# A change to a kernel

A Trainium2 kernel in raw Bass. Each change is traced through the code before it is run; then its result is given, and at the end why.

## The inputs

From the reference program:

~~~python
D_MODEL = 1024
BATCH = 1
SEQ = 512
DEPTH = 2
HEAD_DIM = 64
A_HEADS = 8
A_KV_HEADS = 2
B_GROUPS = ((128, 1), (512, 4), (2048, 16))
B_HEADS_PER_GROUP = 4
B_HEADS = len(B_GROUPS) * B_HEADS_PER_GROUP
GRID_W = 64
ROPE_THETA = 10000.0
Q_BLOCK = 128
N_EXPERTS = 16
N_GROUPS = 4
EXPERTS_PER_GROUP = N_EXPERTS // N_GROUPS
TOP_K = 2
D_EXPERT = 256
LN_EPS = 1e-5
RMS_EPS = 1e-6
DN_ALPHA = (2.0 * DEPTH) ** 0.25
DN_BETA = (8.0 * DEPTH) ** -0.25
A_Q = A_HEADS * HEAD_DIM
A_KV = A_KV_HEADS * HEAD_DIM
B_W = B_HEADS * HEAD_DIM
B_OUT = B_HEADS_PER_GROUP * HEAD_DIM
N_IN = A_Q + 2 * A_KV + 3 * B_W + 2 * D_MODEL
IN_SPLITS = (A_Q, A_Q + A_KV, A_Q + 2 * A_KV, A_Q + 2 * A_KV + B_W,
             A_Q + 2 * A_KV + 2 * B_W, A_Q + 2 * A_KV + 3 * B_W)
EPS = 1e-6
D_FF = 4 * D_MODEL
N_EVEN = (DEPTH + 1) // 2
N_ODD = DEPTH // 2
CHUNK = 128
BLOCK_Q = 128
REL_BUCKETS = 32
REL_MAX_DIST = 128
N_BIAS_HEADS = 8
SSD_D_INNER = D_MODEL
SSD_HEAD_DIM = 64
SSD_GROUPS = 4
def setup_inputs(seed=0):
    out = dict(first_inputs(seed))
    for name, value in second_inputs(seed + 1).items():
        if name != "x":
            out[name + "_2"] = value
    return out
def setup_inputs(seed=0):
    import zlib
    import numpy as np
    out = dict(_drawn_inputs(seed))
    spreads = {}
    factors = {'b_ada': 3.191,
     'q_norm_g': 8.0,
     'k_norm_g': 21.918,
     'router_bias': 2.669,
     'e_conv_b_2': 5.899,
     'e_D_2': 16.072,
     'o_sinks_2': 8.0}
    for name, (base, spread) in spreads.items():
        noise = np.random.default_rng([zlib.crc32(name.encode()), seed]).standard_normal(out[name].shape)
        drawn = base * np.exp(spread * noise) if base else spread * noise
        out[name] = jnp.asarray(drawn.astype(out[name].dtype))
    for name, factor in factors.items():
        out[name] = (out[name] * factor).astype(out[name].dtype)
    return out
~~~

## The kernel

This version passes the check below. Parts that the changes do not touch are left out, as marked.

~~~python
import itertools
import math
from contextlib import ExitStack, contextmanager
import numpy as np
import concourse.bass as bass
from concourse import mybir
F32 = mybir.dt.float32
F32R = mybir.dt.float32r
ALU = mybir.AluOpType
ACT = mybir.ActivationFunctionType
AX = mybir.AxisListType.X
P = 128
S = 512
NT = S // P
D = 1024
KD = D // P
DEPTH = 2
HD = 64
A_HEADS, A_KV = 8, 2
B_HEADS = 12
BG = 4
REACH = 64
CLS = 4
N_EXP, EPG, D_EXP = 16, 4, 256
SIDE = 128
BLOCKS = (2 * S + N_EXP * (P - 1)) // P
# ... lines 27 to 29 left out
LN_EPS, RMS_EPS = 1e-5, 1e-6
HALF = 2048
C_GATE, C_QKD, C_VD = 3072, 768, 2304
SSD_HEADS, SSD_GROUPS, SSD_STATE = 16, 4, 128
RET_HEADS, RET_V = 4, 256
BIAS_W = 640
BIAS_AT = 147456
# ... lines 37 to 39 left out
def fresh(name):
    return f"{name}_{next(_serial)}"
def on_chip(nc, name, shape, dtype=F32, side=None, line=LINE):
    return nc.sbuf_tensor(name, shape, dtype, side=side, align_bytes=line if 4 * math.prod(shape[1:]) >= 512 else 32)
# ... lines 44 to 51 left out
def stage(nc, names):
    nc.reset_free_semaphores(sorted(nc.free_semaphores))
    with ExitStack() as c:
        sems = [c.enter_context(nc.semaphore(fresh(n))) for n in names.split()]
        with nc.Block() as block:
            yield (block, *sems)
        nums = sorted(s.num for s in sems)
        assert nums == list(range(nums[0], nums[-1] + 1))
        nc.multi_engine_barrier(nc.engines, sems_to_clear=range(nums[0], nums[-1] + 1))
def bcast(ap, axis, n):
    u = ap.unsqueeze(axis)
    return u.to_broadcast([n if i == axis else d for i, d in enumerate(u.shape)])
def chain(pe, out, lhs, rhs, ks, first=True, last=True):
    for i, k in enumerate(ks):
        mm = pe.matmul(out, lhs(k), rhs(k), start=first and i == 0, stop=last and i == len(ks) - 1)
    return mm
def chain3(pe, out, lhs, rhs, ks, first=True, last=True):
# ... lines 69 to 74 left out
def warm_up(k, pe, bank, n=12):
    for _ in range(n):
        pe.matmul(k.ps[:, bank, 0:P], k.ident[:], k.ident[:], start=True, stop=True)
class Weights:
    NAMES = "half0_landed half1_landed high_done low_done half_read"
    def __init__(self, k, sems):
        self.k = k
        self.landed, (self.high, self.low, self.read) = sems[0:2], sems[2:5]
# ... lines 83 to 117 left out
def pair_of(nc, c, name, shape, side=None):
    return tuple(c.enter_context(on_chip(nc, fresh(name + e), shape, F32R, side=side, line=2 * LINE)) for e in ("_hi", "_lo"))
def constants():
# ... lines 121 to 124 left out
    row, col = (tok // 64).astype(f), (tok % 64).astype(f)
# ... lines 126 to 130 left out
    band = np.zeros((P, 3, 2, 2, 256), f)
# ... lines 132 to 138 left out
    cls = np.zeros((P, 2, BG, P), f)
# ... lines 140 to 155 left out
    hot = np.zeros((33, BIAS_W), f)
# ... lines 157 to 174 left out
class Core:
    def __init__(self, nc, c, A, K):
        self.nc, self.A, self.K = nc, A, K
        sb = lambda n, s: c.enter_context(on_chip(nc, fresh(n), s, F32))
        self.mod = sb("mod", [P, 48])
        self.cond = sb("cond", [P, 2, KD])
        self.parts = tuple(c.enter_context(on_chip(nc, n, [P, 2, HALF], F32R, line=4 * LINE)) for n in ("w_hi", "w_lo"))
        self.x = sb("x_res", [P, NT, D])
        self.ring = sb("ring", [P, 2, HALF])
        self.ident = sb("ident_sb", [P, P])
        self.ps = c.enter_context(nc.psum_tensor("ps", [P, 8, 512], F32))
        self.sums = nc.dram_tensor("mod_sums", [2, P, 32 * P], F32, kind="Internal").ap()
        self.sums_2 = nc.dram_tensor("mod_sums_2", [2 * DEPTH, P, 24 * P], F32, kind="Internal").ap()
        self.row_moves = [c.enter_context(nc.semaphore(n)) for n in ("rows_scattered", "rows_got0", "rows_got1", "rows_got2", "rows_got3")]
        self.ahead = [c.enter_context(nc.semaphore(n)) for n in ("ahead0_landed", "ahead1_landed")]
        self.ahead_n = 48 * DEPTH
        self.first_units = c.enter_context(nc.semaphore("first_units"))
        self.bias_moved = c.enter_context(nc.semaphore("bias_moved"))
        self.x_moved = c.enter_context(nc.semaphore("x_moved"))
        self.slots_x = nc.dram_tensor("slots_x", [BLOCKS * P, D], F32, kind="Internal").ap()
        self.slots_y = nc.dram_tensor("slots_y", [BLOCKS * P, D], F32, kind="Internal").ap()
        self.scratch = nc.dram_tensor("scratch", [4 * S * D], F32, kind="Internal").ap()
# ... lines 197 to 199 left out
    def load_ahead(self, sp, pairs):
        for i, (dst, src) in enumerate(pairs):
            sp.dma_start(dst, src).then_inc(self.ahead[i], 16)
    def first_halves(self, w, c0, n=512, kt=KD, feature=False):
        raw = lambda i, a, b: self.ring[:, i, 0:a * b].rearrange("p (k n) -> p k n", k=a)
        if feature:
            return [(raw(i, KD, 256), w[:, :, c0 + 256 * i:c0 + 256 * (i + 1)]) for i in range(2)]
        return [(raw(i, kt // 2, n), w[:, kt // 2 * i:kt // 2 * (i + 1), c0:c0 + n]) for i in range(2)]
def split_products(pe, W, u, i, outs, weight, other, ks, weight_left, first=True, last=True):
# ... lines 209 to 217 left out
def feature_unit(k, pe, W, hT, u, b, before=None):
# ... lines 219 to 221 left out
        wv = [W.part(a, i, KD, 256) for a in range(2)]
        split_products(pe, W, u, i, [k.ps[:, 4 * b + 2 * i + m, :] for m in range(2)], lambda a, m, q: wv[a][:, q, m * P:(m + 1) * P],
                       lambda a, m, q: hT[a][:, q, :], range(KD), True).then_inc(W.read, 1)
def token_unit(k, pe, W, hT, u, b, n, kt=KD, before=None):
    for i in range(2):
        if before is not None:
            before(i)
        wv = [W.part(a, i, kt // 2, n) for a in range(2)]
# ... lines 230 to 274 stand in the diff
        @block.tensor
        def _(pe):
            pe.wait_ge(bias_in, 32)
            pe.wait_ge(neg_done, 1)
# ... lines 279 to 305 stand in the diff
    def __init__(self, k, c, sems, which, width):
        self.k, self.which, self.width = k, which, width
        self.landed, (self.sum, self.step) = sems[0:2], sems[2:4]
        self.slots = c.enter_context(on_chip(k.nc, fresh("cols_slots"), [P, 2, KD, width], F32))
        self.acc = c.enter_context(on_chip(k.nc, fresh("cols_acc"), [P, self.COUNT * width], F32))
    def start(self, dve):
        dve.nop().then_inc(self.sum, 2)
    def load(self, sp, s, i, src):
        sp.wait_ge(self.sum, s + 1)
        sp.dma_start(self.slots[:, i], src).then_inc(self.landed[i], 16)
    def work(self, dve, s, i, round_, at):
        V, slot, acc, cond = self.k.nc.vector, self.slots[:, i], self.acc[:, bass.ds(at, self.width)], self.k.cond[:, self.which, :]
        dve.wait_ge(self.landed[i], 16 * round_ + 16)
        V.tensor_scalar(acc, slot[:, 0, :], cond[:, 0:1], None, ALU.mult).then_inc(self.step, 1)
# ... lines 320 to 323 left out
class Handover:
    NAMES = ("row_landed rows_made row_out tile_done y_out half_sq y_sum y_root x_added x_sq x_root in_made turned high_out low_out "
             "gate_out hand_step")
    def __init__(self, k, c, sems, y, out, xn, junk, sums=None, gains=None, rows=None, whole=False, late_rows=None):
        sb = lambda name, s: c.enter_context(on_chip(k.nc, fresh(name), s, F32))
        self.k, self.y, self.out, self.xn, self.junk, self.sums, self.gains, self.whole = k, y, out, xn, junk, sums, gains, whole
# ... lines 330 to 333 left out
            self.raw, self.scale, self.shift = rows or (sb("braw", [6, 512]), sb("scale_row", [P, D]), sb("shift_row", [P, D]))
            self.ones = sb("ones_m", [P, P])
        (self.row_landed, self.rows_made, self.row_out, self.tile_done, self.y_out, self.half_sq, self.y_sum, self.y_root, self.x_added,
         self.x_sq, self.x_root, self.in_made, self.turned, self.high_out, self.low_out, self.gate_out, self.step) = sems
        self.started = 1 if out is None else 2
    def pair(self, t):
        ps = self.k.ps
# ... lines 341 to 345 left out
    def load(self, sp, sums, b, gains):
        if sums is not None:
            sp.dma_start(self.sums, sums).then_inc(self.row_landed, 16)
# ... lines 349 to 351 left out
    def start(self, dve):
        self.k.nc.vector.memset(self.eps[:], RMS_EPS).then_inc(self.step, 1)
        if self.out is not None:
            self.k.nc.vector.memset(self.ones[:], 1.0).then_inc(self.step, 1)
    def row(self, pe, r, bank):
# ... lines 357 to 364 left out
        for r, bank in zip((4, 5), self.gate_banks()):
            mm = self.row(pe, r, bank)
        mm.then_inc(self.rows_made, 1)
    def shift_out(self, act, b0):
        act.wait_ge(self.rows_made, 1)
        self.k.nc.scalar.copy(self.shift[:].rearrange("p (b n) -> p b n", b=2), self.k.ps[:, b0:b0 + 2, :]).then_inc(self.row_out, 1)
    def scale_out(self, dve, b0):
        dve.wait_ge(self.rows_made, 1)
        halves = lambda ap: ap.rearrange("p (b n) -> p b n", b=2)
        self.k.nc.vector.scalar_tensor_tensor(halves(self.scale[:]), self.k.ps[:, b0 + 2:b0 + 4, :], 1.0, halves(self.gains[:, 0, :]),
                                              ALU.add, ALU.mult).then_inc(self.row_out, 1)
# ... lines 376 to 410 left out
    def high(self, act, t):
        act.wait_ge(self.turned, t + 1)
        self.k.nc.scalar.copy(self.four(self.out[0][:, :, t * P:(t + 1) * P]), self.pair(t).rearrange("p b (q n) -> p b q n", n=P)).then_inc(self.high_out, 1)
# ... lines 414 to 423 left out
        V, y, x = self.k.nc.vector, self.y[:, t, :], self.k.x[:, t, :]
# ... lines 425 to 428 left out
    def modulate(self, dve, t, link):
        V, xn = self.k.nc.vector, self.xn[:, t % 2, :]
# ... lines 431 to 451 left out
def by_tile(k, pe, W, u, hand, src, kt):
    half = kt // 2
# ... lines 454 to 518 left out
    link = Link(dve, hand.step)
    link.n = hand.started
# ... lines 521 to 560 left out
class Heads:
    NAMES = "start_done gated sq_made ms_made rooted y_made turned high_out low_out head_step"
    def __init__(self, k, c, sems, src, out, nh, before=None, after=None, column=None, row=None, squares=None):
        sb = lambda name, s: c.enter_context(on_chip(k.nc, fresh(name), s, F32))
        self.k, self.src, self.out, self.nh, self.before, self.after, self.column, self.row = k, src, out, nh, before, after, column, row
        self.sq = sb("head_squares", [P, 2, D]) if squares is None else squares
# ... lines 567 to 569 left out
        self.link = None
# ... lines 571 to 574 left out
    def start(self, dve):
        self.link = Link(dve, self.step)
        self.k.nc.vector.memset(self.eps[:], RMS_EPS).then_inc(self.start_done, 1)
# ... lines 578 to 597 left out
        V, y, m = self.k.nc.vector, self.src[:, t, :], self.ms[:, t, :]
# ... lines 599 to 603 left out
        ins = V.tensor_tensor(self.per_head(y), self.per_head(y), bcast(m, 2, D // self.nh), ALU.mult)
# ... lines 605 to 617 left out
    def high(self, act, t):
        act.wait_ge(self.turned, t + 1)
        dst = self.out[0][:, :, t * P:(t + 1) * P]
        if self.column is None:
            ins = self.k.nc.scalar.copy(dst, self.turned_view(t))
        else:
            ins = self.k.nc.scalar.activation(dst, self.turned_view(t), ACT.Copy, scale=self.column)
        ins.then_inc(self.high_out, 1)
    def low(self, dve, t):
        dve.wait_ge(self.high_out, t + 1)
        V, cols = self.k.nc.vector, slice(t * P, (t + 1) * P)
# ... lines 629 to 633 left out
def norm_projection(k, w, y, first, heads, ahead, next_ahead, hand_of=None):
    nc = k.nc
    half = KD // 2
    with ExitStack() as c:
# ... lines 638 to 641 left out
        H = Heads(k, c, sems[5:15], out=out, **heads)
        y_done, row_in = sems[15:17]
        hand, mod = hand_of(c, sems[17:]) if hand_of is not None else (None, None)
        row = None
        if hand is not None:
            y_done = hand.y_out
            row = c.enter_context(on_chip(nc, fresh("norm_row"), [P, D], F32))
# ... lines 649 to 755 left out
        def _(sp):
            W.came_ahead(sp, ahead)
            sp.wait_ge(W.low, 4)
            k.load_ahead(sp, next_ahead)
        @block.scalar
        def _(act):
            W.split_high(act, 0, 0, 16)
            for q in range(4):
                act.wait_ge(t_done, q + 1)
                nc.scalar.copy(soT[0][:, q, :], k.ps[:, q, :]).then_inc(s_high, 1)
            W.split_high(act, 0, 1, 16)
            hand.shift_out(act, 4)
            hand_over_on_scalar(k, act, hand, ahead + 16)
# ... lines 769 to 809 left out
class SidePieces:
    NAMES = "piece0_landed piece1_landed piece2_landed piece3_landed sum0_stored sum1_stored piece_used piece_step"
    WIDTH, ROWS = 512, 2
    EACH = KD // ROWS
    def __init__(self, k, c, sems, which, src, dst, slots=4):
        self.n = slots
        self.k, self.which, self.src, self.dst = k, which, src, dst
        self.landed, self.stored, (self.used, self.step) = sems[0:4], sems[4:6], sems[6:8]
        self.slots = c.enter_context(on_chip(k.nc, fresh("pieces"), [P, self.n, self.ROWS, self.WIDTH], F32))
        self.acc = c.enter_context(on_chip(k.nc, fresh("piece_sums"), [P, 2, self.WIDTH], F32))
# ... lines 820 to 829 left out
        V, (s, r) = self.k.nc.vector, divmod(j, self.EACH)
        slot, acc, cond = self.slots[:, j % self.n], self.acc[:, s % 2, :], self.k.cond[:, self.which(s), :]
# ... lines 832 to 851 left out
    NAMES = "b_landed sums_landed ones_done b_done sum_done mod_done"
    def __init__(self, k, c, sems, sums, b, n, out, plus_one, gains, acc=None, banks=(6, 7)):
        sb = lambda n_, s: c.enter_context(on_chip(k.nc, fresh(n_), s, F32))
        self.k, self.sums, self.b, self.n, self.out, self.plus_one, self.gains = k, sums, b, n, out, plus_one, gains
        self.b_landed, self.landed, self.ones_done, self.b_done, self.sum_done, self.mod_done = sems
        self.acc = sb("sums", [P, n, P]) if acc is None else acc
        self.raw, self.ones, self.bcol = sb("braw", [n + 16, P]), sb("ones_m", [P, 1]), sb("bcol", [P, n + 16])
        self.banks = banks
        self.nr = n + (16 if gains is not None else 0)
    def start_load(self, sp):
        n = self.n
        if self.sums is not None:
            sp.dma_start(self.acc[:], self.sums).then_inc(self.landed, 16)
        sp.dma_start(self.raw[0:n, :], self.b.rearrange("(j p) -> j p", p=P)).then_inc(self.b_landed, 16)
        if self.gains is not None:
            sp.dma_start(self.raw[n:n + 16, :], self.gains.rearrange("g (k p) -> (g k) p", p=P)).then_inc(self.b_landed, 16)
# ... lines 868 to 880 left out
    def start(self, dve):
        self.k.nc.vector.memset(self.ones[:], 1.0).then_inc(self.ones_done, 1)
    def finish(self, dve, link):
        V, k, n, nr, bcol, out = self.k.nc.vector, self.k, self.n, self.nr, self.bcol, self.out
# ... lines 885 to 894 left out
    NAMES = "router_landed w_split"
    def __init__(self, k, c):
        sb = lambda n, s, t=F32: c.enter_context(on_chip(k.nc, fresh(n), s, t))
        self.k = k
        self.wr, self.wp = sb("wr", [P, KD, N_EXP]), pair_of(k.nc, c, "wr", [P, KD, N_EXP])
        self.rb, self.before = sb("rb", [P, N_EXP]), sb("before_sb", [P, 4, 4])
        self.steps, self.first_of, self.tri = sb("steps", [P, STEPS]), sb("first_of", [P, N_EXP, N_EXP]), sb("tri_sb", [P, P])
    def signals(self, sems):
        self.landed, self.w_split = sems
# ... lines 904 to 912 left out
        V = self.k.nc.vector
# ... lines 914 to 921 left out
def norm_to_hT(k, out, rms, eps, scale, shift, affine=None, store=None, src=None, mod=None, router=None, ahead=None, reload=None):
# ... lines 923 to 927 left out
        sb = lambda n, s: c.enter_context(on_chip(nc, fresh(n), s, F32))
        xn = k.ring[:].rearrange("p b n -> p (b n)").rearrange("p (t d) -> p t d", t=NT)
        ex, st, mv = sb("less_high", [P, 4, S]), sb("stats", [P, NT, 2, 6]), sb("mv", [P, NT, 2])
        tmp, rstd, nb = (sb(n, [P, rounds, NT]) for n in ("var", "rstd", "neg_mean"))
# ... lines 932 to 937 left out
        tail = ModulationTail(k, c, sems[0:6], *mod) if mod is not None else None
# ... lines 939 to 979 left out
            def invert(r, t):
                dve.wait_ge(root_done, r * NT + t + 1)
                f = rstd[:, r, t:t + 1]
                if rms:
                    V.reciprocal(f, f).then_inc(factors, 1)
                else:
                    link(V.reciprocal(f, f))
                    V.scalar_tensor_tensor(nb[:, r, t:t + 1], mv[:, t, 0:1], -1.0, f, ALU.mult, ALU.mult).then_inc(factors, 1)
# ... lines 988 to 1035 left out
            def normalise(r, t):
                act.wait_ge(factors, r * NT + t + 1)
                dst = xn[:, t, :] if r == rounds - 1 and store is None else src[:, t, :]
                if rms:
                    ins = nc.scalar.activation(dst, src[:, t, :], ACT.Copy, scale=rstd[:, r, t:t + 1])
                else:
                    ins = nc.scalar.activation(dst, src[:, t, :], ACT.Identity, scale=rstd[:, r, t:t + 1], bias=nb[:, r, t:t + 1])
                ins.then_inc(normed, 1)
# ... lines 1044 to 1075 left out
                def transposes(t, qs):
                    pe.wait_ge(normed, (rounds - 1) * NT + t + 1)
                    for q in qs:
                        mm = pe.transpose(k.ps[:, q, t * P:(t + 1) * P], xn[:, t, q * P:(q + 1) * P], k.ident[:])
                        if t == NT - 1:
                            mm.then_inc(t_done, 1)
# ... lines 1082 to 1113 left out
        sb = lambda n, s: c.enter_context(on_chip(nc, fresh(n), s, F32))
        v0c = T["v0c"]
# ... lines 1116 to 1124 left out
        side = SidePieces(k, c, sems[5:], lambda s: 0, w_side, side_out, slots=3)
# ... lines 1126 to 1268 left out
                V.tensor_copy(T["qaT"][:, q, :], k.ps[:, q, :]).then_inc(q_out, 1)
            W.done(dve, U - 1, 1)
            for j in (2, 3):
                last = V.tensor_copy(T["vc"][:, j, :, 0:HD], k.ps[:, 4 + j, :].rearrange("p (h d) -> p h d", d=HD))
            link(last)
            dve.wait_ge(t_done, 6)
            link(V.tensor_copy(T["kaT"][:, 1, :], k.ps[:, 1, :]))
def order_v0(k, v0c, v0):
    n = BG * (HD + 1)
    back = k.scratch[0:S * n]
    rows = back.rearrange("(t n) -> t n", n=n)
    v0 = v0[:].rearrange("p c h d -> p c (h d)")
    return [[(back.rearrange("(i f) -> i f", i=P), v0c[:].rearrange("p r h d -> p (r h d)"))],
            [(v0[:, 1:4, :], rows[64:448].rearrange("(c p) n -> p c n", p=P)), (v0[64:P, 0, :], rows[0:64]), (v0[0:64, 4, :], rows[448:512])]]
# ... lines 1283 to 1295 left out
def attention(k, groups, loads=(), space=None, late=(), ahead=None, warm=12, round_at=None):
# ... lines 1297 to 1409 left out
        def _(pool):
            for i in range(N):
                if of_class[i]:
                    pool.wait_ge(max_done, i + 1)
                    x = per_head(sc[:, i % 3], i)
                    nc.gpsimd.tensor_tensor(x, x, bcast(nm(i), 2, width(i)), ALU.add).then_inc(less_done, 1)
# ... lines 1416 to 1766 left out
            def normalise(r, t):
                at = norms.index((r, t)) + 1
                act.wait_ge(var_done, at)
                nc.scalar.activation(rstd[:, r, t:t + 1], var[:, r, t:t + 1], ACT.Sqrt).then_inc(root_done, 1)
                act.wait_ge(factors, at)
                if r and t >= 2:
                    act.wait_ge(turned, t - 1)
                dst = xn[:, t % 2, :] if r else k.x[:, t, :]
                nc.scalar.activation(dst, k.x[:, t, :], ACT.Identity, scale=rstd[:, r, t:t + 1], bias=nb[:, r, t:t + 1]).then_inc(normed, 1)
# ... lines 1776 to 1819 left out
            def invert(r, t):
                dve.wait_ge(root_done, norms.index((r, t)) + 1)
                f = rstd[:, r, t:t + 1]
                link(V.reciprocal(f, f))
                V.scalar_tensor_tensor(nb[:, r, t:t + 1], mv[:, t, 0:1], -1.0, f, ALU.mult, ALU.mult).then_inc(factors, 1)
# ... lines 1825 to 1896 left out
RAW, PARTS, DIRECT = 4, 6, 2
# ... lines 1898 to 1910 left out
def moe(k, l, hT, wg, wu, wd, grow, router, early):
# ... lines 1912 to 1914 left out
    with ExitStack() as c:
# ... lines 1916 to 1926 left out
        nb, start, shift = sb("nb_r", [P, N_EXP]), sb("start_r", [P, N_EXP]), sb("shift_r", [P, N_EXP])
# ... lines 1928 to 1938 left out
        xn = k.ring[:].rearrange("p b n -> p (b n)").rearrange("p (t d) -> p t d", t=NT)
# ... lines 1940 to 1955 left out
        raw_landed, x_landed, y_stored = (raw0, raw1, raw2, raw3), (x0_landed, x1_landed), (y0_stored, y1_stored)
# ... lines 1957 to 2165 left out
        def _(dve):
# ... lines 2167 to 2235 left out
            def split_x(b):
                dve.wait_ge(xh_done, b + 1)
                hi, lo = xT[b % 2]
                V.tensor_tensor(features(lo), k.ps[:, x_bank(b):x_bank(b) + 2, :], features(hi).bitcast(F32), ALU.subtract).then_inc(xs_done, 1)
# ... lines 2240 to 2251 left out
            for b in range(NB + 1):
# ... lines 2253 to 2259 left out
                if v >= 0:
                    dve.wait_ge(ah_done, v + 1)
                    hi, lo = (aT[v % 2][a][:].rearrange("p f n -> p (f n)") for a in range(2))
                    V.tensor_tensor(lo, k.ps[:, 4, 256 * (v % 2):256 * (v % 2 + 1)], hi.bitcast(F32), ALU.subtract).then_inc(al_done, 1)
# ... lines 2264 to 2269 left out
                    dve.wait_ge(sg_done, b + 1)
                    if b >= 2:
                        dve.wait_ge(at_done, b - 1)
                    V.tensor_tensor(act_t[:, b % 2, :], k.ps[:, b % 2, D_EXP:2 * D_EXP], sg[:, b % 2, :], ALU.mult).then_inc(act_done, 1)
            scaled_rows(NB - 1)
            dve.wait_ge(x_scaled, NT)
            for t in range(NT):
                dve.wait_ge(got[t], 32 * l + 32)
# ... lines 2278 to 2329 stand in the diff
    groups = []
    for pair in range(A_HEADS // 2):
        for t in range(NT):
            for h in (2 * pair, 2 * pair + 1):
                p0, g = 64 * (h % 2), h // 4
                head = (T["qaT"][p0:p0 + 64, pair, t * P:(t + 1) * P], T["kaT"][p0:p0 + 64, g, :],
                        [T["kva"][:, j, 128 + 64 * g:192 + 64 * g] for j in range(NT)])
                groups.append(dict(kind="global", heads=[head], out=T["oa"][:, t, h * HD:(h + 1) * HD]))
    return groups
def dilated_groups(T, band, cls):
    groups = []
    for t in range(NT):
        for odd in range(2):
            rows, heads = slice(64 * odd, 64 * odd + 64), []
            for g in range(2):
                for half in range(2):
                    q, kk = (T[n][rows, 2 * g + half, t * P:(t + 1) * P] for n in ("qcT", "kcT"))
                    heads.append((q, kk, [T["vc"][:, t, BG * g + 2 * half + odd, :]]))
            u = T["U12"][:, 2 * t + odd].rearrange("p g h d -> p (g h) d")
            groups.append(dict(kind="dilated", heads=heads, bias=cls[:, odd], out=u[:, :, 0:HD + 1], nm=u[:, :, HD + 1]))
        for odd in range(2):
            rows, heads = slice(64 * odd, 64 * odd + 64), []
            for half in range(2):
                heads.append((T["q0T"][rows, half, t * P:(t + 1) * P], T["k0T"][rows, half, t * P:t * P + 256],
                              [T["v0"][:, t + j, 2 * half + odd, :] for j in range(2)]))
            u = T["U0"][:, 2 * t + odd]
            groups.append(dict(kind="dilated", heads=heads, bias=band[:, 0 if t == 0 else 2 if t == NT - 1 else 1, odd],
# ... lines 2357 to 2366 stand in the diff
    with ExitStack() as c:
        block, *sems, free_act, free_dve, moved = c.enter_context(
            stage(nc, Weights.NAMES + (f" {SidePieces.NAMES}" if side_of is not None else "") + " free_act free_dve moved"))
        W = Weights(k, sems[0:5])
        side = SidePieces(k, c, sems[5:], lambda s: 1, *side_of[1:], slots=slots) if side_of is not None else None
        ST = side_of[0] if side_of is not None else 0
        SJ = ST * SidePieces.EACH
        pieces = lambda u: range(SJ * u // N, SJ * (u + 1) // N)
        @block.sync
        def _(sp):
            def weights(u, i):
                c0, n, major, *_r = plan[u]
                if major == "feature":
# ... lines 2380 to 2386 left out
            for u in range(N):
# ... lines 2388 to 2394 left out
                if u == 1:
                    sp.wait_ge(k.bias_moved, 32)
                    for dst, src in loads:
                        sp.dma_start(dst, src).then_inc(moved, 16)
            if loads:
                sp.wait_ge(moved, 16 * len(loads))
# ... lines 2401 to 2403 left out
        def _(pe):
            W.start_read(pe)
            for u, (c0, n, major, *_r) in enumerate(plan):
# ... lines 2407 to 2411 left out
                elif major == "few":
                    for i in range(2):
                        wv = [W.part(a, i, KD // 2, n) for a in range(2)]
                        split_products(pe, W, u, i, [k.ps[0:n, 4 * (u % 2), :]], lambda a, m, q: wv[a][:, q - 4 * i, :],
                                       lambda a, m, q: hT[a][:, q, :], range(4 * i, 4 * i + 4), True, first=i == 0, last=i == 1).then_inc(W.read, 1)
# ... lines 2417 to 2460 left out
def conv_projection(k, w, hT, xbc, z, T, side_of, ahead):
# ... lines 2462 to 2466 left out
    with ExitStack() as c:
# ... lines 2468 to 2470 left out
        par, tri, ones, dt = T["par"], T["tri"], sb("ones", [P, P]), T["dt"]
        log_decay, nacs, eacs, dte, etot = (T[n] for n in ("log_decay", "nacs", "eacs", "dte", "etot"))
        e, zs, z2, acc, cs = (sb(n, [P, NT, H]) for n in ("e_sp", "z_sp", "z2_sp", "acc_sp", "cs_ss"))
# ... lines 2474 to 2705 left out
def mlp(k, w1, w2, hT, y, ahead, side_of=None, mod=None, next_ahead=None, store=None):
    nc = k.nc
    with ExitStack() as c:
        hid = pair_of(nc, c, "hid", [P, KD, S])
        ex = c.enter_context(on_chip(nc, fresh("hid_exact"), [P, 4, S], F32))
# ... lines 2711 to 2746 left out
        def _(act):
            act.nop().then_inc(W.high, 2)
            for u in range(1, 4 * C):
                W.split_high(act, u, 0, 16 * u + 16)
                if u == 4 * C - 2 and side is not None:
                    hand.shift_out(act, 0)
                W.split_high(act, u, 1, 16 * u + 16)
            hand_over_on_scalar(k, act, hand, ahead + 16)
        @block.gpsimd
        def _(pool):
            W.start_low(pool)
            with pool.Fori(0, C) as ch:
                for j in range(4):
                    for i in range(2):
                        W.split_low(pool, 4 * ch + j, i)
# ... lines 2762 to 2862 left out
        def _(sp):
            k.load_ahead(sp, next_ahead)
# ... lines 2865 to 2998 left out
        def _(sp):
            sp.dma_start(lr[:], bcast(lam, 0, P)).then_inc(in_landed, 16)
            sp.wait_ge(in_landed, 16)
            k.load_ahead(sp, next_ahead)
# ... lines 3003 to 3145 left out
        def _(sp):
            sp.dma_start(dec[:], k.K["ret_decay"]).then_inc(in_landed, 16)
            sp.wait_ge(in_landed, 16)
            k.load_ahead(sp, next_ahead)
        @block.scalar
        def _(act):
            round_ahead(k, act, ahead)
# ... lines 3153 to 3254 left out
            def transposes(x, bank, n):
                for q in range(n):
                    for t in range(NT):
                        mm = pe.transpose(k.ps[:, bank + q, t * P:(t + 1) * P], x(t, q), k.ident[:])
                    mm.then_inc(t_done, 1)
# ... lines 3260 to 3477 left out
~~~

## The check

Each version is built for the chip and then run in the instruction-level simulator with its race detector on. The run must end, and the outputs must be finite and agree with the reference within bounds. A version can fail by a data race, a semaphore race, a deadlock, NaN or inf, wrong values, a read of memory that it has not written, or a refusal by the build. The simulator fills memory that was never written with NaN and refuses most reads of bytes that still belong to an earlier tile.

## Change 1, to the kernel above

~~~diff
--- before.py
+++ after.py
@@ -230,45 +230,49 @@
         split_products(pe, W, u, i, [k.ps[:, 4 * b + t, 0:n] for t in range(NT)], lambda a, t, q: wv[a][:, q - kt // 2 * i, :],
                        lambda a, t, q: hT[a][:, q, t * P:(t + 1) * P], range(kt // 2 * i, kt // 2 * (i + 1)), False,
                        first=i == 0, last=i == 1).then_inc(W.read, 1)
-def start_up(k, x_source, w, b):
+def start_up(k, hT, x_source, w, b, ahead):
     nc, A = k.nc, k.A
     with ExitStack() as c:
-        craw = c.enter_context(on_chip(nc, fresh("craw"), [P, 2, KD], F32))
-        slots = c.enter_context(on_chip(nc, fresh("first_slots"), [P, 4, KD, 512], F32))
-        acc = c.enter_context(on_chip(nc, fresh("first_acc"), [P, 4, 512], F32))
+        sb = lambda n, s: c.enter_context(on_chip(nc, fresh(n), s, F32))
+        craw, slots, acc = sb("craw", [P, 2, KD]), sb("first_slots", [P, 4, KD, 512]), sb("first_acc", [P, 4, 512])
+        braw, bcol, ones = sb("braw", [16, P]), sb("bcol", [P, 16]), sb("ones_m", [P, 1])
+        ex, st, mv = sb("less_high", [P, KD, S]), sb("stats", [P, NT, 2, 6]), sb("mv", [P, NT, 2])
+        var, rstd, nb = (sb(n, [P, NT]) for n in ("var", "rstd", "neg_mean"))
         H = 8
-        hot, rel = c.enter_context(on_chip(nc, fresh("hot"), [33, BIAS_W], F32)), c.enter_context(on_chip(nc, fresh("rel"), [33, H], F32))
-        row = c.enter_context(on_chip(nc, fresh("bias_row"), [H, BIAS_W], F32))
+        hot, rel, row = sb("hot", [33, BIAS_W]), sb("rel", [33, H]), sb("bias_row", [H, BIAS_W])
+        xn = k.ring[:].rearrange("p b n -> p (b n)").rearrange("p (t d) -> p t d", t=NT)
         flat = k.scratch[BIAS_AT:BIAS_AT + H * P * BIAS_W]
         small = k.scratch[BIAS_AT + H * P * BIAS_W:BIAS_AT + H * (P + 1) * BIAS_W]
-        block, in_landed, ident_landed, w0, w1, w2, w3, cond_done, acc_done, bias_in, neg_done, row_done, row_out, step, *sems = c.enter_context(
-            stage(nc, f"in_landed ident_landed w0 w1 w2 w3 cond_done acc_done bias_in neg_done row_done row_out step {ModulationTail.NAMES}"))
-        tail = ModulationTail(k, c, sems, None, b, 16, k.mod, (8,), None, acc=acc[:].rearrange("p i (j n) -> p (i j) n", n=P))
-        landed = (w0, w1, w2, w3)
+        (block, in_landed, ident_landed, b_landed, x0, x1, x2, x3, wa0, wb0, wa1, wb1, wa2, wb2, wa3, wb3, bias_in, neg_done, cond_done, row_done, row_out,
+         ones_done, b_turned, b_done, var_done, root_done, factors, normed, t_done, acc_done, sum_done, mod_done, high_out, near, low_act, low_dve, step) = c.enter_context(
+            stage(nc, "in_landed ident_landed b_landed x0 x1 x2 x3 wa0 wb0 wa1 wb1 wa2 wb2 wa3 wb3 bias_in neg_done cond_done row_done row_out "
+                      "ones_done b_turned b_done var_done root_done factors normed t_done acc_done sum_done mod_done high_out near low_act low_dve step"))
+        x_landed, w_landed = (x0, x1, x2, x3), ((wa0, wb0), (wa1, wb1), (wa2, wb2), (wa3, wb3))
+        blocks = (0, 2, 1, 3)
+        order = (0, 1, 2, 3, 4, 5, 7, 6)
+        act_adds = (0, 1, 2, 5)
+        shift, scale = k.mod[:, 0:KD], k.mod[:, KD:2 * KD]
         @block.sync
         def _(sp):
             for i, name in enumerate(("c", "c_2")):
                 sp.dma_start(craw[:, i, :], A[name].rearrange("a (k p) -> (a p) k", p=P), allow_slow_non_contiguous=True).then_inc(in_landed, 16)
-            for i in range(4):
-                sp.dma_start(slots[:, i], w[:, :, 512 * i:512 * (i + 1)]).then_inc(landed[i], 16)
+            for t in range(NT):
+                sp.dma_start(k.x[:, t, :], x_source[:, t, :]).then_inc(x_landed[t], 16)
             sp.dma_start(k.ident[:], k.K["ident"]).then_inc(ident_landed, 16)
-            tail.start_load(sp)
+            sp.dma_start(braw[:], b.rearrange("(j p) -> j p", p=P)).then_inc(b_landed, 16)
+            for i, s in enumerate(blocks):
+                for half in range(2):
+                    q = slice(4 * half, 4 * half + 4)
+                    sp.dma_start(slots[:, i, q, :], w[:, q, 512 * s:512 * (s + 1)]).then_inc(w_landed[i][half], 16)
+            sp.wait_ge(row_out, 2)
+            sp.dma_start(small.rearrange("(h n) -> h n", h=H), row[:]).then_inc(k.bias_moved, 16)
+            sp.wait_ge(k.bias_moved, 16)
+            sp.dma_start(flat.rearrange("(h p n) -> h p n", p=P, n=BIAS_W), bcast(small.rearrange("(h n) -> h n", h=H), 1, P)).then_inc(k.bias_moved, 16)
+            sp.wait_ge(t_done, KD)
+            k.load_ahead(sp, ahead)
             for t in range(NT):
-                sp.dma_start(k.x[:, t, :], x_source[:, t, :]).then_inc(k.x_moved, 16)
-            sp.wait_ge(ident_landed, 16)
-            sp.wait_ge(tail.b_landed, 16)
-            sp.wait_ge(k.x_moved, 16 * NT)
-        @block.scalar
-        def _(act):
-            act.dma_start(hot[:], k.K["bucket_hot"]).then_inc(bias_in, 16)
-            act.dma_start(rel[0:32, :], A["rel_bias_2"]).then_inc(bias_in, 16)
-            act.wait_ge(in_landed, 32)
-            nc.scalar.activation(k.cond[:], craw[:], ACT.Silu).then_inc(cond_done, 1)
-            act.wait_ge(row_out, 2)
-            act.dma_start(small.rearrange("(h n) -> h n", h=H), row[:]).then_inc(k.bias_moved, 16)
-            act.wait_ge(k.bias_moved, 16)
-            act.wait_ge(acc_done, 4)
-            act.dma_start(flat.rearrange("(h p n) -> h p n", p=P, n=BIAS_W), bcast(small.rearrange("(h n) -> h n", h=H), 1, P)).then_inc(k.bias_moved, 16)
+                sp.wait_ge(x_landed[t], 16)
+                sp.nop().then_inc(k.x_moved, 16)
         @block.gpsimd
         def _(pool):
             nc.gpsimd.memset(rel[32:33, :], NEG).then_inc(neg_done, 1)
@@ -279,27 +283,121 @@
             pe.matmul(k.ps[0:H, 0, :], rel[:], hot[:, 0:512], start=True, stop=True)
             pe.matmul(k.ps[0:H, 1, 0:P], rel[:], hot[:, 512:BIAS_W], start=True, stop=True).then_inc(row_done, 1)
             pe.wait_ge(ident_landed, 16)
-            pe.wait_ge(acc_done, 4)
-            tail.add_up(pe)
+            pe.wait_ge(b_landed, 16)
+            pe.transpose(k.ps[:, 7, 0:16], braw[:], k.ident[0:16, 0:16]).then_inc(b_turned, 1)
+            pe.wait_ge(row_out, 2)
+            pe.wait_ge(b_done, 1)
+            def transposes(t, q):
+                mm = pe.transpose(k.ps[:, q, t * P:(t + 1) * P], xn[:, t, q * P:(q + 1) * P], k.ident[:])
+                if t == NT - 1:
+                    mm.then_inc(t_done, 1)
+            for t in range(NT):
+                pe.wait_ge(normed, t + 1)
+                for q in order[:-1]:
+                    transposes(t, q)
+            pe.wait_ge(ones_done, 1)
+            for i, s in enumerate(blocks):
+                pe.wait_ge(acc_done, i + 1)
+                for j in range(4):
+                    mm = pe.matmul(k.ps[:, 6, 4 * s + j:4 * s + j + 1], acc[:, s, j * P:(j + 1) * P], ones[:], start=True, stop=True)
+                mm.then_inc(sum_done, 1)
+            pe.wait_ge(mod_done, 2)
+            for t in range(NT):
+                transposes(t, 6)
+        @block.scalar
+        def _(act):
+            act.dma_start(hot[:], k.K["bucket_hot"]).then_inc(bias_in, 16)
+            act.dma_start(rel[0:32, :], A["rel_bias_2"]).then_inc(bias_in, 16)
+            act.wait_ge(in_landed, 32)
+            nc.scalar.activation(k.cond[:], craw[:], ACT.Silu).then_inc(cond_done, 1)
+            def normalise(t):
+                act.wait_ge(factors, t + 1)
+                nc.scalar.activation(xn[:, t, :], k.x[:, t, :], ACT.Identity, scale=rstd[:, t:t + 1], bias=nb[:, t:t + 1]).then_inc(normed, 1)
+            for t in range(NT):
+                act.wait_ge(var_done, t + 1)
+                nc.scalar.activation(rstd[:, t:t + 1], var[:, t:t + 1], ACT.Sqrt).then_inc(root_done, 1)
+                if t >= 1:
+                    normalise(t - 1)
+            normalise(NT - 1)
+            def high(i):
+                q = order[i]
+                act.wait_ge(mod_done, 1 if q < 4 else 2)
+                act.wait_ge(t_done, i + 1)
+                nc.scalar.activation(hT[0][:, q, :], k.ps[:, q, :], ACT.Identity, scale=scale[:, q:q + 1], bias=shift[:, q:q + 1]).then_inc(high_out, 1)
+            def add(q):
+                act.wait_ge(near, act_adds.index(q) + 1)
+                nc.scalar.activation(hT[1][:, q, :], ex[:, q, :], ACT.Identity, bias=shift[:, q:q + 1]).then_inc(low_act, 1)
+            for i in range(4):
+                high(i)
+            for q in range(3):
+                add(q)
+            for i in range(4, KD):
+                high(i)
+            add(5)
+            act.wait_ge(high_out, KD)
+            act.wait_ge(low_act, len(act_adds))
         @block.vector
         def _(dve):
             link = Link(dve, step)
             V = nc.vector
-            tail.start(dve)
+            V.memset(ones[:], 1.0).then_inc(ones_done, 1)
             dve.wait_ge(row_done, 1)
             V.tensor_copy(row[:, 0:512], k.ps[0:H, 0, :]).then_inc(row_out, 1)
             V.tensor_copy(row[:, 512:BIAS_W], k.ps[0:H, 1, 0:P]).then_inc(row_out, 1)
+            def invert(t):
+                dve.wait_ge(root_done, t + 1)
+                f = rstd[:, t:t + 1]
+                link(V.reciprocal(f, f))
+                V.scalar_tensor_tensor(nb[:, t:t + 1], mv[:, t, 0:1], -1.0, f, ALU.mult, ALU.mult).then_inc(factors, 1)
+            for t in range(NT):
+                dve.wait_ge(x_landed[t], 16)
+                V.bn_stats(st[:, t, 0, :], k.x[:, t, 0:512])
+                link(V.bn_stats(st[:, t, 1, :], k.x[:, t, 512:D]))
+                link(V.bn_aggr(mv[:, t, :], st[:, t, :, :].rearrange("p a b -> p (a b)")))
+                V.tensor_scalar(var[:, t:t + 1], mv[:, t, 1:2], LN_EPS, None, ALU.add).then_inc(var_done, 1)
+                if t >= 1:
+                    invert(t - 1)
+            invert(NT - 1)
+            dve.wait_ge(b_turned, 1)
+            link(V.tensor_copy(bcol[:], k.ps[:, 7, 0:16]))
+            link(V.tensor_scalar(bcol[:, KD:2 * KD], bcol[:, KD:2 * KD], 1.0, None, ALU.add))
+            dve.nop().then_inc(b_done, 1)
             dve.wait_ge(cond_done, 1)
-            for i in range(4):
-                dve.wait_ge(landed[i], 16)
-                a = acc[:, i, :]
-                link(V.tensor_scalar(a, slots[:, i, 0, :], k.cond[:, 0, 0:1], None, ALU.mult))
-                for q in range(1, KD):
-                    ins = V.scalar_tensor_tensor(a, slots[:, i, q, :], k.cond[:, 0, q:q + 1], a, ALU.mult, ALU.add)
+            def columns(half):
+                dve.wait_ge(sum_done, 2 * half + 2)
+                for a in (4 * half, KD + 4 * half):
+                    ins = V.tensor_tensor(k.mod[:, a:a + 4], k.ps[:, 6, a:a + 4], bcol[:, a:a + 4], ALU.add)
+                    if a < KD:
+                        link(ins)
+                ins.then_inc(mod_done, 1)
+            def less_high(i):
+                q = order[i]
+                dve.wait_ge(high_out, i + 1)
+                ins = V.scalar_tensor_tensor(ex[:, q, :], k.ps[:, q, :], scale[:, q:q + 1], hT[0][:, q, :].bitcast(F32), ALU.mult, ALU.subtract)
+                if q in act_adds:
+                    ins.then_inc(near, 1)
+                else:
+                    link(ins)
+                    V.tensor_scalar(hT[1][:, q, :], ex[:, q, :], shift[:, q:q + 1], None, ALU.add).then_inc(low_dve, 1)
+            for i, s in enumerate(blocks):
+                a = acc[:, s, :]
+                for q in range(KD):
+                    if q % 4 == 0:
+                        dve.wait_ge(w_landed[i][q // 4], 16)
+                    f = k.cond[:, 0, q:q + 1]
+                    ins = V.tensor_scalar(a, slots[:, i, q, :], f, None, ALU.mult) if q == 0 else \
+                        V.scalar_tensor_tensor(a, slots[:, i, q, :], f, a, ALU.mult, ALU.add)
                     if q < KD - 1:
                         link(ins)
                 ins.then_inc(acc_done, 1)
-            tail.finish(dve, link)
+                if i == 2:
+                    columns(0)
+            for i in range(3):
+                less_high(i)
+            columns(1)
+            for i in range(3, KD):
+                less_high(i)
+            dve.wait_ge(low_dve, KD - len(act_adds))
 class SideColumns:
     NAMES = "cols0_landed cols1_landed cols_sum cols_step"
     COUNT = 12
@@ -2278,52 +2376,49 @@
                 for i in range(2):
                     src = k.ring[:, t // 2, (t % 2) * D:(t % 2 + 1) * D] if i == 0 else raw_sep[:, t // 2, (t % 2) * D:(t % 2 + 1) * D]
                     link(V.scalar_tensor_tensor(k.x[:, t, :], src, wts[:, i, t:t + 1], k.x[:, t, :], ALU.mult, ALU.add))
-def first_layer(k, l, last_store):
+def first_layer(k, l, last_store, g1, g2, hT):
     nc, A = k.nc, k.A
     kp = lambda ap: ap.rearrange("l (k p) n -> l p k n", p=P)[l]
     sums, next_sums = k.sums[0], k.sums[1]
     WIDE = SidePieces.WIDTH
-    with ExitStack() as c:
-        sb = lambda n, s: c.enter_context(on_chip(nc, fresh(n), s, F32))
-        g1, g2 = sb("g1row", [P, D]), sb("g2row", [P, D])
-        hT = pair_of(nc, c, "hT", [P, KD, S])
-        with ExitStack() as m:
-            T = {"qa": m.enter_context(on_chip(nc, fresh("qa"), [P, NT, 512], F32))}
-            with ExitStack() as q:
-                sq = lambda n, s: q.enter_context(on_chip(nc, fresh(n), s, F32))
-                T.update(kva=sq("kva", [P, NT, 256]), vc=sq("vc", [P, NT, 2 * BG, HD + 1]), v0=sq("v0", [P, 5, BG, HD + 1]), v0c=sq("v0c", [P, CLS, BG, HD + 1]),
-                         q0T=sq("q0T", [P, 2, S]), k0T=sq("k0T", [P, 2, S + 2 * REACH]), qcT=sq("qcT", [P, 4, S]), kcT=sq("kcT", [P, 4, S]),
-                         qaT=sq("qaT", [P, 4, S]), kaT=sq("kaT", [P, 2, S]))
+    with ExitStack() as m:
+        T = {"qa": m.enter_context(on_chip(nc, fresh("qa"), [P, NT, 512], F32))}
+        with ExitStack() as q:
+            sq = lambda n, s: q.enter_context(on_chip(nc, fresh(n), s, F32))
+            T.update(kva=sq("kva", [P, NT, 256]), vc=sq("vc", [P, NT, 2 * BG, HD + 1]), v0=sq("v0", [P, 5, BG, HD + 1]), v0c=sq("v0c", [P, CLS, BG, HD + 1]),
+                     q0T=sq("q0T", [P, 2, S]), k0T=sq("k0T", [P, 2, S + 2 * REACH]), qcT=sq("qcT", [P, 4, S]), kcT=sq("kcT", [P, 4, S]),
+                     qaT=sq("qaT", [P, 4, S]), kaT=sq("kaT", [P, 2, S]))
+            if l:
                 norm_to_hT(k, hT, False, LN_EPS, k.mod[:, 8:16], k.mod[:, 0:8], ahead=k.first_halves(kp(A["w_in"]), 0))
-                ada = [kp(A["w_ada"]), A["w_ada"][DEPTH - 1].rearrange("(k p) n -> p k n", p=P)]
-                in_projection(k, kp(A["w_in"]), hT, T, A["q_norm_g"][l], A["k_norm_g"][l],
-                              lambda s: ada[0][:, :, 2 * D + s * WIDE:2 * D + (s + 1) * WIDE], lambda s: sums[:, s * WIDE:(s + 1) * WIDE], 48 * l + 16, 64 * l + 64)
-                T["oa"] = T["qa"]
-                sr = lambda n, s: m.enter_context(on_chip(nc, fresh(n), s, F32, side="right"))
-                T.update(U0=sr("U0", [P, 2 * NT, 2, HD + 2]), U12=sr("U12", [P, 2 * NT, 2, 2, HD + 2]))
-                with ExitStack() as b:
-                    work = b.enter_context(on_chip(nc, fresh("work"), [P, 4, 512], F32))
-                    band, cls = (b.enter_context(on_chip(nc, fresh(n), s, F32)) for n, s in (("band", [P, 3, 2, 2, 256]), ("cls", [P, 2, BG, P])))
-                    attention(k, global_groups(T) + dilated_groups(T, band, cls),
-                              loads=[[(band[:], k.K["bias_band"]), (cls[:], k.K["bias_class"]),
-                                      (k.slots_x.rearrange("(b p) d -> p b d", p=P), bcast(k.K["zeros"], 1, BLOCKS))]] + order_v0(k, T["v0c"], T["v0"]),
-                              space=(k.ring[:, 1, :].rearrange("p (a n) -> p a n", a=4), work[:]),
-                              ahead=k.first_halves(kp(A["w_in"]), C_GATE, feature=True)[0:1], round_at=48 * l + 32)
-            first = k.sums_2[0].rearrange("p (l n) -> l p n", l=2)[l]
-            w_first = A["mod_w_2"][0, 0].rearrange("(k p) (l n) -> l p k n", p=P, l=DEPTH)[l]
-            n_next = 2 * D // WIDE
-            at = lambda ap, s: ap[..., s * WIDE:(s + 1) * WIDE]
-            branches(k, kp(A["w_in"]), kp(A["w_branch_a"]), kp(A["w_branch_b"]), kp(A["w_out"]), hT, T,
-                     (sums[:, D:3 * D], A["b_ada"][l][3 * D:5 * D], 16, k.mod[:, 24:40], (8,), None), sums, A["b_ada"][l][2 * D:6 * D], g1, g2, 48 * l + 32,
-                     (lambda s: 0 if s < n_next else 1, lambda s: at(ada[1], s) if s < n_next else at(w_first, s - n_next),
-                      lambda s: at(next_sums, s) if s < n_next else at(first, s - n_next)))
-        with ExitStack() as m:
-            router = Router(k, m)
-            ex = lambda ap, kp: ap.rearrange("l e (p k) n -> l e p k n", k=kp)[l]
-            wg, wu = ex(A["w_exp_gate"], KD), ex(A["w_exp_up"], KD)
-            early = ExpertBuffers(k, m, wg, wu)
-            out_projection(k, hT, kp(A["w_out"]), g1, (A["ln1_g"][l], A["ln1_b"][l]), k.mod[:, 32:40], k.mod[:, 24:32], router, early, 48 * l + 48)
-            moe(k, l, hT, wg, wu, ex(A["w_exp_down"], 2), g2, router, early)
+            ada = [kp(A["w_ada"]), A["w_ada"][DEPTH - 1].rearrange("(k p) n -> p k n", p=P)]
+            in_projection(k, kp(A["w_in"]), hT, T, A["q_norm_g"][l], A["k_norm_g"][l],
+                          lambda s: ada[0][:, :, 2 * D + s * WIDE:2 * D + (s + 1) * WIDE], lambda s: sums[:, s * WIDE:(s + 1) * WIDE], 48 * l + 16, 64 * l + 64)
+            T["oa"] = T["qa"]
+            sr = lambda n, s: m.enter_context(on_chip(nc, fresh(n), s, F32, side="right"))
+            T.update(U0=sr("U0", [P, 2 * NT, 2, HD + 2]), U12=sr("U12", [P, 2 * NT, 2, 2, HD + 2]))
+            with ExitStack() as b:
+                work = b.enter_context(on_chip(nc, fresh("work"), [P, 4, 512], F32))
+                band, cls = (b.enter_context(on_chip(nc, fresh(n), s, F32)) for n, s in (("band", [P, 3, 2, 2, 256]), ("cls", [P, 2, BG, P])))
+                attention(k, global_groups(T) + dilated_groups(T, band, cls),
+                          loads=[[(band[:], k.K["bias_band"]), (cls[:], k.K["bias_class"]),
+                                  (k.slots_x.rearrange("(b p) d -> p b d", p=P), bcast(k.K["zeros"], 1, BLOCKS))]] + order_v0(k, T["v0c"], T["v0"]),
+                          space=(k.ring[:, 1, :].rearrange("p (a n) -> p a n", a=4), work[:]),
+                          ahead=k.first_halves(kp(A["w_in"]), C_GATE, feature=True)[0:1], round_at=48 * l + 32)
+        first = k.sums_2[0].rearrange("p (l n) -> l p n", l=2)[l]
+        w_first = A["mod_w_2"][0, 0].rearrange("(k p) (l n) -> l p k n", p=P, l=DEPTH)[l]
+        n_next = 2 * D // WIDE
+        at = lambda ap, s: ap[..., s * WIDE:(s + 1) * WIDE]
+        branches(k, kp(A["w_in"]), kp(A["w_branch_a"]), kp(A["w_branch_b"]), kp(A["w_out"]), hT, T,
+                 (sums[:, D:3 * D], A["b_ada"][l][3 * D:5 * D], 16, k.mod[:, 24:40], (8,), None), sums, A["b_ada"][l][2 * D:6 * D], g1, g2, 48 * l + 32,
+                 (lambda s: 0 if s < n_next else 1, lambda s: at(ada[1], s) if s < n_next else at(w_first, s - n_next),
+                  lambda s: at(next_sums, s) if s < n_next else at(first, s - n_next)))
+    with ExitStack() as m:
+        router = Router(k, m)
+        ex = lambda ap, kp: ap.rearrange("l e (p k) n -> l e p k n", k=kp)[l]
+        wg, wu = ex(A["w_exp_gate"], KD), ex(A["w_exp_up"], KD)
+        early = ExpertBuffers(k, m, wg, wu)
+        out_projection(k, hT, kp(A["w_out"]), g1, (A["ln1_g"][l], A["ln1_b"][l]), k.mod[:, 32:40], k.mod[:, 24:32], router, early, 48 * l + 48)
+        moe(k, l, hT, wg, wu, ex(A["w_exp_down"], 2), g2, router, early)
     norm_to_hT(k, None, False, LN_EPS, None, None, affine=(A["ln2_g"][l], A["ln2_b"][l]), store=last_store,
                mod=(next_sums[:, 0:2 * D], A["b_ada"][DEPTH - 1][0:2 * D], 16, k.mod, (8,), None))
 def global_groups(T):
@@ -2357,10 +2452,16 @@
                                out=u[:, :, 0:HD + 1], nm=u[:, :, HD + 1]))
     return groups
 def first_block(k):
-    start_up(k, k.A["x"].rearrange("a (i r) d -> (a i) r d", r=CLS), k.A["w_ada"][0].rearrange("(k p) n -> p k n", p=P), k.A["b_ada"][0][0:2 * D])
+    nc, A = k.nc, k.A
     mid = k.scratch[2 * S * D:3 * S * D].rearrange("(i r d) -> r i d", r=CLS, d=D)
-    for l in range(DEPTH):
-        first_layer(k, l, mid)
+    with ExitStack() as c:
+        sb = lambda n, s: c.enter_context(on_chip(nc, fresh(n), s, F32))
+        g1, g2 = sb("g1row", [P, D]), sb("g2row", [P, D])
+        hT = pair_of(nc, c, "hT", [P, KD, S])
+        kp = lambda ap: ap.rearrange("(k p) n -> p k n", p=P)
+        start_up(k, hT, A["x"].rearrange("a (i r) d -> (a i) r d", r=CLS), kp(A["w_ada"][0]), A["b_ada"][0][0:2 * D], k.first_halves(kp(A["w_in"][0]), 0))
+        for l in range(DEPTH):
+            first_layer(k, l, mid, g1, g2, hT)
 def project(k, w, hT, plan, loads=(), side_of=None, slots=3, ahead=None):
     nc = k.nc
     N = len(plan)
~~~

### Trace

1. The diff, in order.
 - `start_up` signature: gains `hT` and `ahead`.
 - Its buffers: `braw`, `bcol`, `ones`, `ex`, `st`, `mv`, `var`, `rstd`, `nb`; `xn` is a view of `k.ring`. The tail object goes. The stage now has 36 semaphores.
 - SP: x arrives on `x0..x3`; w in half slots on `w_landed`; the bias DMAs move here from ACT; `load_ahead` and four nops on `k.x_moved` are added.
 - PE: transposes to banks 0-5 and 7, sums in bank 6, then transposes in bank 6.
 - ACT: sqrt, normalise, `high`, `add`.
 - DVE: statistics, `bcol`, accumulation, `columns`, `less_high`.
 - `first_layer`: takes `g1`, `g2`, `hT`; its first norm runs only for `l` nonzero. `first_block` allocates these three.

2. Space, in bytes per partition. Printed Core buffers: 192+64+32768+16384+16384+512 = 66304. `g1`, `g2`, `hT`: 40960, giving 107264. `start_up`: 64+65536+8192 for the first three, 512+64+32 next, 16384 for `ex`, 192+32+96, 2560+32+2560, giving 203520. The Trainium skill's SBUF page leaves about 208 KiB, 212992 bytes. About 9.2 KiB remains before padding and unprinted names, so the printed sum fits.

3. Statistics handshake. DVE at t=0 posts `var_done` 1; at t=1 it posts 2 and `invert(0)` waits `root_done` 1. ACT takes the root of tile 0 on `var_done` 1, the root of tile 1 on 2, then `normalise(0)` on `factors` 1. The last trip: `invert(3)` needs `root_done` 4, which ACT posts after `var_done` 4 and before `normalise(2)`, whose `factors` 3 came from `invert(2)`. There is no cycle. The first `bn_stats` is unlinked, but does the aggregate read it early? The second is linked and both run in order on one engine; `Link`'s body is left out, so the exact wait is not visible, and nothing printed contradicts it.

4. Banks 0, 1 and 7 at the start. PE writes the bias row in banks 0 and 1, and DVE copies both with `row_out` reaching 2. PE has `pe.wait_ge(row_out, 2)` before any normal transpose. The bias transpose in bank 7 is read by `V.tensor_copy(bcol[:], k.ps[:, 7, 0:16])`, linked, then `b_done`; PE waits `b_done` 1. `bcol` is produced under that name before `columns` reads it. These reuses are closed.

5. Transposed banks. For t=3 the `t_done` increments come in the order 0,1,2,3,4,5,7. ACT `high(0)` waits `t_done` 1 and `mod_done` 1, so bank 0 has all four tiles; PE is then on other banks. `less_high(i)` waits `high_out` i+1, hence DVE reads a bank after ACT has finished with it. Last trip: `high(7)` takes q=6 at `t_done` 8, whose transposes follow `pe.wait_ge(mod_done, 2)`. Closed by those counts.

6. Is there a circular wait between `add` and `high`? ACT does `high(0..3)`, then `add(0..2)` needing `near` 1,2,3. DVE supplies these from `less_high(0..2)`, needing `high_out` 3. Then `columns(1)` gives `mod_done` 2 and ACT goes on. `add(5)` needs `near` 4, from `less_high(5)` at `high_out` 6; ACT has issued all eight by then. The stage is not stuck.

7. Bank 6 is used by two engines during the sums. PE, trip i: `pe.wait_ge(acc_done, i + 1)`, then four matmuls into `k.ps[:, 6, 4 * s + j:4 * s + j + 1]`. With `blocks = (0, 2, 1, 3)`, trips 0 and 1 fill columns 0-3 and 8-11, and `sum_done` becomes 2. DVE at i=2 issues `ins.then_inc(acc_done, 1)`, raising it to 3, and only then runs `columns(0)`: `dve.wait_ge(sum_done, 2)` and two `tensor_tensor` reads of `k.ps[:, 6, a:a + 4]`, a=0 and 8.
   The question is whether PE can be writing bank 6 during these reads. PE's trip 2 (s=1, columns 4-7) needs `acc_done` 3, which DVE posted just before the reads. No wait of PE ahead of trip 2's matmuls covers them: `mod_done` is first awaited, for 2, after all four trips. DVE's wait for `sum_done` 2 covers trips 0 and 1 only.
   So the trip 2 writes and the `columns(0)` reads are unordered, and one event releases both. Columns are disjoint, but the partitions are all 128 and the bank is the same. The Trainium skill's PSUM page says the hazard is per bank and quadrant, that disjoint columns still collide, and that TensorE writes against VectorE reads raise an error and corrupt readers. Followed to a failure.

8. `columns(1)`. It waits `sum_done` 4, after which PE is held at `mod_done` 2 before the bank 6 transposes. That second use is ordered. The start flags of the one-column matmuls clear bits and not data, so earlier sums stay.

9. `k.mod` on DVE: the scale write of `columns(0)` carries `mod_done`, and `less_high(0)` reads scale after `high_out` 1, which ACT posts after `mod_done` 1. For half 1, `less_high(4)` follows `high_out` 5 after `mod_done` 2. Both are transitively ordered.

10. Ring reuse: `load_ahead` waits `t_done` 8, PE's last transpose, and matmuls complete in program order by the skill's tensor page. No xn read is outstanding.

11. `k.x_moved`. Formerly four DMAs added 16 each, 64 in all; now `sp.nop().then_inc(k.x_moved, 1)` runs four times, so the value is 4. `in_projection` is still passed `64 * l + 64`, but its use is left out, and so are all later waits on `x_moved`. If one of them expects 64, the run would stop there; the printed lines do not show one.

12. `first_layer` moves. The first `load_ahead` of layer 0 is now in `start_up`, adding 16 to each ahead semaphore as the skipped norm did; `hT` is filled there by `high`, `add` and DVE lows, with end waits on all three counts. No unwritten read appears.

13. Forecast: the bank 6 overlap in step 7 is unordered on every schedule and lies in the first stage. The changed `x_moved` count is a possible later hang that rests on unseen lines. The likeliest first failure is a PSUM bank conflict between PE's third group of sum matmuls and DVE's `columns(0)`.

Verdict before the run: it fails with a data race (chance of passing: 20 in 100).

### Result

The version failed with a data race.

~~~text
PsumBankConflict: PSUM bank conflict (core 0): PE WRITE(ps) and the earlier DVE READ(ps) both use PSUM bank 6, partitions 0-31, and nothing orders them: the earlier instruction is DVE instruction #54 and engine PE is only synchronized with DVE instructions through #53.
Prior Instruction I-320 : DVE TensorTensor wait:S[sum_done_53]>=2 out=[dt.float32@mod_0_set:[[48, 128], [1, 4]]] in=[dt.float32@ps_set+3072:[[4096, 128], [1, 4]], dt.float32@bcol_13_set:[[16, 128], [1, 4]]] op=AluOpType.add  update:S[step_59]++1
Current Instruction I-141 :  PE Matmult wait:S[acc_done_52]>=3 out=[dt.float32@ps_set+3076:[[4096, 128], [1, 1]]] in=[dt.float32@ones_m_14_set:[[1, 128], [1, 1]], dt.float32@first_acc_11_set+512:[[2048, 128], [1, 128]]] start_tensor_calc=True stop_tensor_calc=True tile_size=(128, 128) tile_position=(0, 0) 
~~~

## Trying a fix

Step 7 of the trace found this fault. DVE #54 is the `columns(0)` read at `ps_set+3072`, waiting for `sum_done` 2; PE's matmul at +3076 is column 4 of trip 2, released by `acc_done` 3 from #53.

~~~diff
--- before.py
+++ after.py
@@ -299,4 +299,6 @@
             for i, s in enumerate(blocks):
                 pe.wait_ge(acc_done, i + 1)
+                if i == 2:
+                    pe.wait_ge(mod_done, 1)
                 for j in range(4):
                     mm = pe.matmul(k.ps[:, 6, 4 * s + j:4 * s + j + 1], acc[:, s, j * P:(j + 1) * P], ones[:], start=True, stop=True)
~~~

The second read of `columns(0)` posts `mod_done` 1 and the first is linked before it, so trip 2 follows both. `columns(0)` needs only `sum_done` 2, from trips 0 and 1, so no cycle arises. `columns(1)` posts count 2 after `sum_done` 4, hence after the new wait. No count or space changes. The `x_moved` nops add 16 each, 64 in all, as before. Left-out consumers and a hidden later fault remain the risk. Chance of passing: 86 in 100.

The patched version passed the check.

The run confirms that the one wait closes the bank 6 conflict and that no deadlock or further fault shows in the check; the patched version was not run on a chip. The patch cures the fault. It gives up only the overlap of PE's trip 2 with the reads of `columns(0)`. `columns(1)` needs no such wait, since `sum_done` 4 stands before it and `mod_done` 2 after it.

## Why change 1 failed

The rule comes from the message and from the Trainium skill's PSUM page: accesses by two engines to one bank and quadrant must be ordered, so disjoint columns do not help. Before the change, `add_up` came after `acc_done` 4 and `tail.finish` after all four accumulations; the tail bodies are left out, so their own ordering is not visible. On a chip, overlap in time would raise `PSUM_COLLISION` and corrupt reads, the page says.

The trace in hindsight. The verdict before the run was right, and step 7 decided it. Step 11 is false: it quotes `sp.nop().then_inc(k.x_moved, 1)` and concludes "the value is 4". The diff has `sp.nop().then_inc(k.x_moved, 16)`, run four times, which is 64, as the four DMAs gave before. Step 13's "changed `x_moved` count is a possible later hang" falls with it; the patched version keeps these nops and passes. The doubts in steps 3 and 11 rested on the left-out `Link` body and left-out `x_moved` waits, and step 12's equal `load_ahead` count on the left-out norm body; the passing run shows no checker fault there.

To carry over. When a change lets a second engine use a PSUM bank while another engine still has accesses to make there, check that a chain of waits orders the two, whichever goes first, in every 32-partition quadrant of the bank that both touch. This holds for reads and writes alike, even where the columns are disjoint.
